# A change to a kernel

A Trainium2 kernel in Tile. Each change is traced through the code before it is run; then its result is given, and at the end why.

## The inputs

From the reference program:

~~~python
D_MODEL = 1024
BATCH = 1
SEQ = 512
DEPTH = 1
A_HEADS = 8
A_KV_HEADS = 2
A_HEAD_DIM = 64
WINDOW = 128
BLOCK = 128
B_HEADS = 8
B_NOPE_DIM = 64
B_ROPE_DIM = 32
B_V_DIM = 64
B_Q_RANK = 768
B_KV_RANK = 256
ROPE_THETA = 10000.0
N_GROUPS = 4
EXPERTS_PER_GROUP = 8
N_EXPERTS = N_GROUPS * EXPERTS_PER_GROUP
EXPERT_FF = 256
TOP_K_IN_GROUP = 2
LN_EPS = 1e-5
RMS_EPS = 1e-6
DEEPNORM_ALPHA = (2 * DEPTH) ** 0.25
DEEPNORM_BETA = (8 * DEPTH) ** -0.25
A_Q_COLS = A_HEADS * A_HEAD_DIM
A_KV_COLS = A_KV_HEADS * A_HEAD_DIM
A_WIDTH = A_HEADS * A_HEAD_DIM
B_WIDTH = B_HEADS * B_V_DIM
MIX_WIDTH = A_WIDTH + B_WIDTH
IN_SPLITS = (A_Q_COLS,
             A_Q_COLS + A_KV_COLS,
             A_Q_COLS + 2 * A_KV_COLS,
             A_Q_COLS + 2 * A_KV_COLS + B_Q_RANK,
             A_Q_COLS + 2 * A_KV_COLS + B_Q_RANK + B_KV_RANK)
IN_COLS = A_Q_COLS + 2 * A_KV_COLS + B_Q_RANK + B_KV_RANK + B_ROPE_DIM
NEG_BIG = -1e30
_drawn_inputs = setup_inputs
def setup_inputs(seed: int = 0) -> dict:
    key = jax.random.key(seed)
    ks = jax.random.split(key, 26)
    L, D = DEPTH, D_MODEL
    f32 = jnp.float32
    def nrm(k, shape, scale):
        return jax.random.normal(k, shape, f32) * scale
    offs = jax.random.randint(ks[1], (BATCH, 1), 0, 4096, dtype=jnp.int32)
    positions = jnp.arange(SEQ, dtype=jnp.int32)[None, :] + offs
    return {
        "x": nrm(ks[0], (BATCH, SEQ, D), 1.0),
        "positions": positions,
        "ln_emb_g": 1.0 + nrm(ks[2], (D,), 0.02),
        "ln_emb_b": nrm(ks[3], (D,), 0.02),
        "w_in": nrm(ks[4], (L, D, IN_COLS), D ** -0.5),
        "a_sink": nrm(ks[5], (L, A_HEADS), 1.0),
        "q_a_norm_g": 1.0 + nrm(ks[6], (L, B_Q_RANK), 0.02),
        "w_q_b": nrm(ks[7], (L, B_Q_RANK, B_HEADS * (B_NOPE_DIM + B_ROPE_DIM)), B_Q_RANK ** -0.5),
        "kv_a_norm_g": 1.0 + nrm(ks[8], (L, B_KV_RANK), 0.02),
        "w_kv_b": nrm(ks[9], (L, B_KV_RANK, B_HEADS * (B_NOPE_DIM + B_V_DIM)), B_KV_RANK ** -0.5),
        "out_norm_a_g": 1.0 + nrm(ks[10], (L, A_WIDTH), 0.02),
        "out_norm_b_g": 1.0 + nrm(ks[11], (L, B_WIDTH), 0.02),
        "w_out": nrm(ks[12], (L, MIX_WIDTH, D), MIX_WIDTH ** -0.5 * DEEPNORM_BETA),
        "ln_attn_g": 1.0 + nrm(ks[13], (L, D), 0.02),
        "ln_attn_b": nrm(ks[14], (L, D), 0.02),
        "w_group": nrm(ks[15], (L, D, N_GROUPS), D ** -0.5),
        "b_group": nrm(ks[16], (L, N_GROUPS), 0.01),
        "w_expert": nrm(ks[17], (L, D, N_EXPERTS), D ** -0.5),
        "b_expert": nrm(ks[18], (L, N_EXPERTS), 0.01),
        "w_gate": nrm(ks[19], (L, N_EXPERTS, D, EXPERT_FF), D ** -0.5),
        "w_up": nrm(ks[20], (L, N_EXPERTS, D, EXPERT_FF), D ** -0.5),
        "w_down": nrm(ks[21], (L, N_EXPERTS, EXPERT_FF, D), EXPERT_FF ** -0.5 * DEEPNORM_BETA),
        "ln_ffn_g": 1.0 + nrm(ks[22], (L, D), 0.02),
        "ln_ffn_b": nrm(ks[23], (L, D), 0.02),
    }
def setup_inputs(seed=0):
    import zlib
    import numpy as np
    out = dict(_drawn_inputs(seed))
    spreads = {}
    factors = {'a_sink': 8.0,
     'q_a_norm_g': 5.322,
     'kv_a_norm_g': 4.053,
     'out_norm_a_g': 42.89,
     'out_norm_b_g': 45.474,
     'b_group': 27.894,
     'b_expert': 8.0,
     'ln_ffn_g': 22.529,
     'ln_ffn_b': 23.212}
    for name, (base, spread) in spreads.items():
        noise = np.random.default_rng([zlib.crc32(name.encode()), seed]).standard_normal(out[name].shape)
        drawn = base * np.exp(spread * noise) if base else spread * noise
        out[name] = __import__('jax').numpy.asarray(drawn.astype(out[name].dtype))
    for name, factor in factors.items():
        out[name] = (out[name] * factor).astype(out[name].dtype)
    return out
~~~

## The kernel

This version passes the check below. Parts that the changes do not touch are left out, as marked.

~~~python
from collections import deque
from contextlib import ExitStack
import numpy as np
import concourse.bass as bass
import concourse.bacc as bacc
import concourse.tile as tile
from concourse.bass import ds
from concourse import mybir
from concourse.bass_utils import run_bass_kernel_spmd
F32 = mybir.dt.float32
F32R = mybir.dt.float32r
BF16 = mybir.dt.bfloat16
I32 = mybir.dt.int32
U32 = mybir.dt.uint32
AF = mybir.ActivationFunctionType
ALU = mybir.AluOpType
AX = mybir.AxisListType
P = 128
S = 512
D = 1024
NT = S // P
NK = D // P
H = 8
NE = 32
FF = 256
CAP = 64
NCOMB = 2
LN_EPS = 1e-5
RMS_EPS = 1e-6
ALPHA = 2.0 ** 0.25
BIG = 1e30
C_ID = 0
C_IOTA = C_ID + 128
C_TOK = C_IOTA + CAP
C_DESC = C_TOK + NT
C_CAPS = C_DESC + NE
C_KEEP = C_CAPS + 7
C_MASK = C_KEEP
C_TRI = C_MASK + 384
C_INVA = C_TRI + 128
C_INVB = C_INVA + 32
C_N = C_INVB + 16
# ... lines 43 to 58 left out
def f32v(ap):
    return ap.bitcast(F32)
def build(tc, A, out, dbg=None):
    nc = tc.nc
    V, SC, PO, PE, SY = nc.vector, nc.scalar, nc.gpsimd, nc.tensor, nc.sync
    top = ExitStack()
    def pool(stack, name, bufs=1, side="left", space=None):
        if space is None:
            return stack.enter_context(tc.tile_pool(name=name, bufs=bufs, side=side, reuse_waits="tile"))
        return stack.enter_context(tc.tile_pool(name=name, bufs=bufs, space=space, reuse_waits="tile"))
    def dump(name, ap):
        if dbg is not None and name in dbg:
            SY.dma_start(out=dbg[name], in_=ap)
    yd = nc.dram_tensor("moe_rows", (2 * S, D), F32, kind="Internal").ap()
    side = deque()
    def tick(width=1):
        for g in list(side)[:width]:
            try:
                next(g)
            except StopIteration:
                side.remove(g)
    with top:
# ... lines 81 to 83 left out
        z = [hp.tile([P, D], F32, name=f"z{t}") for t in range(NT)]
        Mb = [hp.tile([P, NE], BF16, name=f"Mb{t}") for t in range(NT)]
        cnti = hp.tile([P, NE // 2 + 1], I32, name="cnti")
        cmb = [hp.tile([P, NE, 3], F32R, name=f"cmb{t}") for t in range(NT)]
        posm = [hp.tile([P, NE], F32, name=f"posm{t}") for t in range(NT)]
        m1 = pool(top, "m1")
        qall = m1.tile([P, NT, H, P], F32R, name="qall", tag="gu2")
        kall = m1.tile([P, 2, 2, S], F32R, name="kall", tag="dn2")
        vas = ExitStack()
        vap = pool(vas, "va")
        va0 = vap.tile([P, NT, P], F32, name="va0")
# ... lines 95 to 101 left out
        cst = cp.tile([P, C_KEEP], F32, name="cst")
        xs = []
        def load_x(t):
            x_ = lp.tile([P, D], F32, name="xt", bufs=3)
            for i in range(2):
                SY.dma_start(out=x_[:, 512 * i:512 * i + 512], in_=A["x"][0, t * P:(t + 1) * P, 512 * i:512 * i + 512])
            xs.append(x_)
        def bvec(pl, src, n, name):
            t = pl.tile([P, n], F32, name=name)
            SY.dma_start(out=t, in_=src.partition_broadcast(P))
            return t
# ... lines 113 to 116 left out
        def chunk_load(pieces):
            n = sum(w for _, w in pieces)
            hs = []
            for kk in range(2):
                wf = wp.tile([P, 4, 512], F32, name="wf", bufs=2)
# ... lines 122 to 127 left out
                wh = wp.tile([P, 4, 512], F32R, name="wh", bufs=2)
                wl = wp.tile([P, 4, 512], F32R, name="wl", bufs=2)
# ... lines 130 to 132 left out
        ident = cst[:, C_ID:C_ID + P]
# ... lines 134 to 137 left out
        mhalf = cp.tile([P, 4], F32, name="mhalf")
        V.memset(mhalf, -0.5)
        def rsqrt(dst, src, mul, eps, post=None):
            n = dst.shape[-1]
            t = small.tile([P, n], F32, name="rsq_t")
            V.tensor_scalar(t, src, mul, eps, ALU.mult, ALU.add)
            if post is None:
                PO.tensor_tensor(dst, t, mhalf[:, :n], ALU.pow)
            else:
                t2 = small.tile([P, n], F32, name="rsq_t2")
                PO.tensor_tensor(t2, t, mhalf[:, :n], ALU.pow)
                V.tensor_scalar(dst, t2, post, None, ALU.mult)
        def ln_stats(src):
            st = small.tile([P, 2, 6], F32, name="ln_st")
            for i in range(2):
                V.bn_stats(st[:, i, :], src[:, 512 * i:512 * i + 512])
            mv = small.tile([P, 2], F32, name="ln_mv")
            V.bn_aggr(mv, st.rearrange("p a b -> p (a b)"))
            rs = small.tile([P, 1], F32, name="ln_rs")
            rsqrt(rs, mv[:, 1:2], 1.0, LN_EPS)
            return mv, rs
        def layer_norm(src, dst, g, b, tmp, parts=1):
            mv, rs = ln_stats(src)
            w = D // parts
            for i in range(parts):
                sl = slice(w * i, w * i + w)
                V.scalar_tensor_tensor(tmp[:, sl], src[:, sl], mv[:, 0:1], g[:, sl], ALU.subtract, ALU.mult)
                V.scalar_tensor_tensor(dst[:, sl], tmp[:, sl], rs, b[:, sl], ALU.mult, ALU.add)
        def split(src, hi, lo, ev=None):
            SC.copy(hi, src)
            (ev or V).tensor_tensor(lo, src, f32v(hi), ALU.subtract)
        def mm3(ps, ah, al, bh, bl, first, last):
            PE.matmul(ps, ah, bh, start=first, stop=False)
            PE.matmul(ps, ah, bl, start=False, stop=False)
            PE.matmul(ps, al, bh, start=False, stop=last)
        ps = pool(top, "ps", bufs=1, space=bass.MemoryType.PSUM)
        def pmm():
            return ps.tile([P, 512], F32, name="pmm", bufs=2)
        def pwo():
            return ps.tile([P, 512], F32, name="pwo", bufs=2)
        def ptr(dt=F32):
            return ps.tile([P, 512], dt, name="ptr", bufs=2)
        def pac():
            return ps.tile([P, 512], F32, name="pac", bufs=1)
        over = []
        def psd(kind):
            tag = {"sum": "pwo", "turn": "ptr" if over else "psd", "logit": "pac" if over else "psd"}.get(kind, "psd")
            return ps.tile([P, 512], F32, name="psd", tag=tag, bufs=2 if tag in ("ptr", "pwo") else 1)
        flip = [0]
        def pproj():
            flip[0] += 1
            return pwo() if flip[0] % 2 else pmm()
        hth = hpl.tile([P, NK, S], F32R, name="hth")
        htl = hpl.tile([P, NK, S], F32R, name="htl")
        chunks = []
        for t in range(NT):
# ... lines 194 to 197 left out
            tmp = lp.tile([P, D], F32, name="lnt")
# ... lines 199 to 212 left out
        cst2 = tp.tile([P, C_N - C_INVA], F32, name="cst2")
        SY.dma_start(out=cst2, in_=A["cst"][:, C_INVA:])
        posi = tp.tile([P, NT], I32, name="posi")
        SY.dma_start(out=posi, in_=A["positions"][0].rearrange("(t p) -> p t", p=P))
        posf = tp.tile([P, NT], F32, name="posf")
        V.tensor_copy(posf, posi)
        NF = 48
        ang = tp.tile([P, NT, NF], F32, name="ang")
# ... lines 221 to 223 left out
        kf = tp.tile([P, NT, NF], F32, name="kf")
        MAGIC = 12582912.0
# ... lines 226 to 234 left out
        hpi = tp.tile([P, 1], F32, name="hpi")
        V.memset(hpi, float(np.pi / 2))
        sn = tp.tile([P, NT, NF], F32, name="sn")
        cs = tp.tile([P, NT, NF], F32, name="cs")
        SC.activation(sn, ang, AF.Sin)
        V.scalar_tensor_tensor(ang, ang, -1.0, ang, ALU.mult, ALU.max)
        SC.activation(cs, ang, AF.Sin, bias=hpi, scale=-1.0)
        def rope_tab(o, n, mul, nm):
            ct = cqp.tile([P, NT, 2, n], F32, name=f"ct{nm}")
            st = cqp.tile([P, NT, 2, n], F32, name=f"st{nm}")
            for j in range(2):
                V.tensor_scalar(ct[:, :, j, :], cs[:, :, o:o + n], mul, None, ALU.mult)
                V.tensor_scalar(st[:, :, j, :], sn[:, :, o:o + n], mul if j else -mul, None, ALU.mult)
            return ct, st
# ... lines 249 to 251 left out
        def rope(dst, src, tab, t, nh, n, scr, scale=None):
            ct, st = tab
            w = 2 * n
            t1 = scr.tile([P, nh, w], F32, name="rp1")
            t2 = scr.tile([P, nh, w], F32, name="rp2")
# ... lines 257 to 272 left out
        rbias = cp.tile([P, 36], F32, name="rbias")
        SY.dma_start(out=rbias[:, 0:4], in_=A["b_group"][0].partition_broadcast(P))
        SY.dma_start(out=rbias[:, 4:36], in_=A["b_expert"][0].partition_broadcast(P))
        gq = cp.tile([P, 6], F32, name="gq")
        gkv = cp.tile([P, 2], F32, name="gkv")
        goa = cp.tile([P, 4], F32, name="goa")
        gob = cp.tile([P, 4], F32, name="gob")
# ... lines 280 to 283 left out
        identr = cqp.tile([P, P], F32R, name="identr")
        V.tensor_copy(identr, ident)
        zr = tp.tile([P, D], F32, name="zr")
# ... lines 287 to 290 left out
        cth = cqp.tile([P, 8, S], F32R, name="cth")
        ctl = cqp.tile([P, 8, S], F32R, name="ctl")
        ssq = [cqp.tile([P, 4], F32, name=f"ssq{t}") for t in range(NT)]
        rq = [cqp.tile([P, 2], F32, name=f"rq{t}") for t in range(NT)]
        krr = [cqp.tile([P, 32], F32, name=f"krr{t}") for t in range(NT)]
# ... lines 296 to 298 left out
        def chunk(ch):
            n, hs = ch
            for t in range(NT):
                pp = pproj()
                for k in range(NK):
                    wh, wl = hs[k // 4]
                    mm3(pp[:, :n], hth[:, k, t * P:(t + 1) * P], htl[:, k, t * P:(t + 1) * P],
                        wh[:, k % 4, :n], wl[:, k % 4, :n], k == 0, k == NK - 1)
                yield t, pp
        def low_rank(t, pp, kk):
            cq_ = scr.tile([P, 512], F32, name="cqt")
            SC.copy(cq_, pp)
            pt = ptr()
            for k in range(4):
                PE.transpose(pt[:, k * P:(k + 1) * P], cq_[:, k * P:(k + 1) * P], ident)
            o = (slice(None), slice(4 * kk, 4 * kk + 4), slice(t * P, (t + 1) * P))
            split(pt.rearrange("p (a b) -> p a b", a=4), cth[o], ctl[o])
        for t, pp in chunk(chunks[0]):
            jk = scr.tile([P, 512], BF16, name="junk")
            SC.activation(jk, pp, AF.Square, accum_out=ssq[t][:, 0:1])
            low_rank(t, pp, 0)
        for t, pp in chunk(chunk_load([(1280, 512)])):
            for j in range(2):
                jk = scr.tile([P, 512], BF16, name="junk")
# ... lines 323 to 328 left out
        for t, pp in chunk(chunk_load([(1792, 32), (512, 256)])):
            rope(krr[t].unsqueeze(1), pp[:, 0:32].unsqueeze(1), tabb, t, 1, 16, scr)
            kr_ = scr.tile([P, 2, 64], F32, name="kar")
            rope(kr_, pp[:, 32:160].rearrange("p (a b) -> p a b", a=2), tabk, t, 2, 32, scr)
            SC.copy(va0[:, t], pp[:, 160:288])
            k2 = scr.tile([P, 2, 2, 2, 64], F32R, name="ka2")
# ... lines 335 to 338 left out
            for i in range(4):
                PE.transpose(pt[:, i * P:(i + 1) * P],
                             k2[:, i // 2, i % 2].rearrange("p a b -> p (a b)"), identr)
            SC.copy(kah[:, :, t * P:(t + 1) * P],
                    f32v(pt[:, 0:256]).rearrange("p (a b) -> p a b", a=2))
            V.tensor_copy(kal[:, :, t * P:(t + 1) * P],
                          f32v(pt[:, 256:512]).rearrange("p (a b) -> p a b", a=2))
        for t, pp in chunk(chunk_load([(0, 512)])):
            qr_ = scr.tile([P, H, 64], F32, name="qar")
            rope(qr_, pp.rearrange("p (a b) -> p a b", a=H), tabq, t, H, 32, scr)
            q2 = scr.tile([P, H, 2, 64], F32R, name="qa2")
            split(qr_, q2[:, :, 0, :], q2[:, :, 1, :])
            for hh in range(2):
                pt = ptr(F32R)
                for i in range(4):
                    PE.transpose(pt[:, i * P:(i + 1) * P],
                                 q2[:, 4 * hh + i].rearrange("p a b -> p (a b)"), identr)
                (SC.copy if hh else V.tensor_copy)(
                    qa[t][:, 4 * hh:4 * hh + 4, :], f32v(pt).rearrange("p (a b) -> p a b", a=4))
        p1.close()
        bst = ExitStack()
        bp = pool(bst, "bkv")
        kth = bp.tile([96, H, S], F32R, name="kth")
        ktl = bp.tile([96, H, S], F32R, name="ktl")
        qth = bp.tile([96, H, S], F32R, name="qth")
        qtl = bp.tile([96, H, S], F32R, name="qtl")
        vb = [bp.tile([P, H, 64], F32, name=f"vb{t}") for t in range(NT)]
# ... lines 366 to 368 left out
        def wprep(dram, g, nk, c0, n):
            hi = w2.tile([P, 6, 384], F32R, name="w2h", bufs=1)
            lo = w2.tile([P, 6, 384], F32R, name="w2l", bufs=1)
            hi, lo = [x_.rearrange("p a b -> p (a b)")[:, :nk * n]
                      .rearrange("p (a b) -> p a b", a=nk) for x_ in (hi, lo)]
            for k in range(nk):
                wf = w2.tile([P, 512], F32, name="wf2", bufs=3)
                SY.dma_start(out=wf[:, :n], in_=dram[k * P:(k + 1) * P, c0:c0 + n])
                SC.activation(hi[:, k, :], wf[:, :n], AF.Copy, scale=g[:, k:k + 1])
                V.scalar_tensor_tensor(lo[:, k, :], wf[:, :n], g[:, k:k + 1], f32v(hi[:, k, :]),
                                       ALU.mult, ALU.subtract)
            return hi, lo
        def heads(src, hi, lo, c, t):
            pt = ptr()
            for i in range(4):
                PE.transpose(pt[:96, i * P:(i + 1) * P], src[:, i, :], ident)
            o = (slice(None), slice(4 * c, 4 * c + 4), slice(t * P, (t + 1) * P))
            split(pt[:96].rearrange("p (a b) -> p a b", a=4), hi[o], lo[o])
        for c in range(2):
            wh, wl = wprep(A["w_kv_b"][0], gkv, 2, 512 * c, 512)
            for t in range(NT):
                ts_ = slice(t * P, (t + 1) * P)
                kt_ = scr.tile([P, 4, 96], F32, name="ktok")
# ... lines 392 to 401 left out
        for c in range(2):
            wh, wl = wprep(A["w_q_b"][0], gq, 6, 384 * c, 384)
            for t in range(NT):
                ts_ = slice(t * P, (t + 1) * P)
                qt_ = scr.tile([P, 4, 96], F32, name="qtok")
# ... lines 407 to 417 left out
        woh = m2.tile([P, 4, D], F32R, name="wobh", tag="h2h")
        wol = m2.tile([P, 4, D], F32R, name="wobl", tag="gu0")
# ... lines 420 to 423 left out
        va = scr.tile([P, NT, P], F32, name="va", bufs=1)
        PO.tensor_copy(va, va0)
        mask = scr.tile([P, 384], F32, name="mask", bufs=1)
        SY.dma_start(out=mask, in_=A["cst"][:, C_MASK:C_MASK + 384])
        def wout(hi, lo, r0, g, stage):
            for k in range(4):
                wf = stage(k)
                SY.dma_start(out=wf, in_=A["w_out"][0, r0 + k * P:r0 + (k + 1) * P, :])
                SC.activation(hi[:, k, :], wf, AF.Copy, scale=g[:, k:k + 1])
                V.scalar_tensor_tensor(lo[:, k, :], wf, g[:, k:k + 1], f32v(hi[:, k, :]), ALU.mult, ALU.subtract)
            return hi, lo
        def finish(t, po, wo):
            woh, wol = wo
            oh = fin.tile([P, 4, P], F32R, name="aoh", bufs=2)
            ol = fin.tile([P, 4, P], F32R, name="aol", bufs=2)
            split(po.rearrange("p (a b) -> p a b", a=4), oh, ol)
            sq = fin.tile([P, 4, P], F32, name="asq")
            SC.activation(sq.rearrange("p a b -> p (a b)"), po, AF.Square)
            s1 = fin.tile([P, P], F32, name="asum")
            V.tensor_reduce(s1, sq.rearrange("p a b -> p b a"), AX.X, ALU.add)
            yield
            for c in range(2):
                pp = pwo()
                for k in range(4):
                    mm3(pp, oh[:, k, :], ol[:, k, :], woh[:, k, 512 * c:512 * c + 512],
                        wol[:, k, 512 * c:512 * c + 512], k == 0, k == 3)
                    if k == 1:
                        if c == 0:
                            sp = psd("sum")
                            PE.matmul(sp[:, 0:1], s1, iota1[:, 0:1], start=True, stop=True)
                            rr = small.tile([P, 1], F32, name="rr")
                            rsqrt(rr, sp[:, 0:1], 1.0 / 512, RMS_EPS)
# ... lines 456 to 459 left out
        def normed(pr, den, n, eng):
            rc = small.tile([P, 1], F32, name="rc")
            V.reciprocal(rc, den)
            eng.tensor_scalar(pr[:, :n], pr[:, :n], rc, None, ALU.mult)
            return pr
        def scores_b(t, h):
            sp = pmm()
            ts_ = slice(t * P, (t + 1) * P)
            mm3(sp, qth[:, h, ts_], qtl[:, h, ts_], kth[:, h, :], ktl[:, h, :], True, True)
            nm = small.tile([P, 1], F32, name="bnm")
            V.tensor_reduce(nm, sp, AX.X, ALU.max, negate=True)
            pr = scr.tile([P, S + 1], F32, name="pr", bufs=3)
            den = small.tile([P, 1], F32, name="den")
            SC.activation(pr[:, :S], sp, AF.Exp, bias=nm, accum_out=den)
            return normed(pr, den, S, V if h % 2 else PO)
        def scores_a(t, h):
            k0, k1 = max(0, t - 1), min(NT, t + 2)
            nk = (k1 - k0) * P
            mo = P if t == 0 else 0
            g = h // 4
            sp = pmm()
            PE.matmul(sp[:, :nk], qa[t][:, h, :], kah[:, g, k0 * P:k1 * P], start=True, stop=False)
            PE.matmul(sp[:, :nk], qa[t][:, h, :], kal[:, g, k0 * P:k1 * P], start=False, stop=True)
            sm = scr.tile([P, 385], F32, name="sm", bufs=2)
            nm = small.tile([P, 1], F32, name="anm")
            V.tensor_tensor_reduce(sm[:, :nk], sp[:, :nk], mask[:, mo:mo + nk], 1.0,
                                   nsink[:, h:h + 1], ALU.add, ALU.min, nm)
            PO.tensor_copy(sm[:, nk:nk + 1], nsink[:, h:h + 1])
            pr = scr.tile([P, S + 1], F32, name="pr", bufs=3)
            den = small.tile([P, 1], F32, name="den")
            SC.activation(pr[:, :nk + 1], sm[:, :nk + 1], AF.Exp, bias=nm, scale=-1.0, accum_out=den)
            return normed(pr, den, nk, V)
        def probs_t(pr, n, ev):
            pt = ptr()
            for k in range(n):
                PE.transpose(pt[:, k * P:(k + 1) * P], pr[:, k * P:(k + 1) * P], ident)
            pT = scr.tile([P, S], F32, name="pT", bufs=3)
            ev(pT[:, :n * P], pt[:, :n * P])
            return pT
        def attend(units, done, hook=lambda i: None, width=lambda i: 1, boost=lambda i: ExitStack(), evs=(SC.copy, V.tensor_copy)):
            prs, pts = {}, {}
            n = len(units)
            for i in range(n + 3):
                with boost(i):
# ... lines 504 to 508 left out
                    if i >= 4 and i % 2 == 0:
                        (t, h0, _, vfn, k0, nk), h1 = units[i - 4], units[i - 3][1]
                        if h0 == 0:
                            po = pac()
                        pp = pts.pop(i - 4), pts.pop(i - 3)
                        for k in range(nk):
# ... lines 515 to 521 left out
        wob = wout(woh, wol, 512, gob, lambda k: bp.tile([P, D], F32, name="wfo", bufs=2))
        attend([(t, h, scores_b, lambda k, h: vb[k][:, h, :], 0, NT) for t in range(NT) for h in range(H)],
               lambda t, po: side.append(finish(t, po, wob)))
        bst.close()
        vas.close()
        m4 = pool(top, "m4")
        m6 = pool(top, "m6")
        pieces = {0: (m2, m3), 1: (m4, m4), 2: (m1, m1), 3: (m6, m6)}
        def src(w, e):
            w = w[0, ds(e, 1)] if not isinstance(e, int) else w[0, e:e + 1]
            return w.rearrange("o (p k) f -> p (o k) f", p=P)
        def load_gu(e, slot):
            gu = pieces[slot][0].tile([P, 2, 8, FF], F32, name=f"w_gu{slot}", tag=f"gu{slot}")
            for k, nm in enumerate(("w_gate", "w_up")):
                SY.dma_start(out=gu[:, k], in_=src(A[nm], e))
            return gu
        def load_dn(e, slot):
            dn = pieces[slot][1].tile([P, 2, D], F32, name=f"w_dn{slot}", tag=f"dn{slot}")
            SY.dma_start(out=dn, in_=src(A["w_down"], e))
            return dn
        def load_pair(e0, slots):
            gu1 = load_gu(e0 + 1, slots[1])
            dn0, dn1 = [load_dn(e0 + i, slots[i]) for i in range(2)]
            gu0 = load_gu(e0, slots[0])
            return (gu0, dn0), (gu1, dn1)
        als = ExitStack()
        rp_ = pool(ats, "route", side="right")
        wop = pool(als, "woa")
        woah = wop.tile([P, 4, D], F32R, name="woah")
        woal = wop.tile([P, 4, D], F32R, name="woal")
        wf3 = m6.tile([P, 4, D], F32, name="wf3", tag="gu3")
        woa = wout(woah, woal, 0, goa, lambda k: wf3[:, k])
        lngb = m6.tile([P, 2, D], F32, name="lngb", tag="dn3")
        for i, nm in enumerate(("ln_attn_g", "ln_attn_b")):
            SY.dma_start(out=lngb[:, i], in_=A[nm][0].partition_broadcast(P))
        lg2, lb2 = lngb[:, 0], lngb[:, 1]
        wr = rp_.tile([P, NK, 36], F32, name="wr")
        SY.dma_start(out=wr[:, :, 0:4], in_=A["w_group"][0].rearrange("(k p) g -> p k g", p=P))
        SY.dma_start(out=wr[:, :, 4:36], in_=A["w_expert"][0].rearrange("(k p) g -> p k g", p=P))
        trif = rp_.tile([P, P], F32, name="trif")
        SY.dma_start(out=trif, in_=A["cst"][:, C_TRI:C_TRI + P])
        tri = rp_.tile([P, P], BF16, name="tri")
        V.tensor_copy(tri, trif)
        onesb = rp_.tile([P, P], BF16, name="onesb")
        V.memset(onesb, 1.0)
        def rt_(n, nm):
            return rp_.tile([P, n], F32, name=nm, bufs=2)
        def first(vals, n, mx, nm, other=None):
            c_ = rt_(n, f"fc{n}")
            V.scalar_tensor_tensor(c_, vals, mx, desc[:, NE - n:], ALU.is_equal, ALU.mult)
            m_ = rt_(1, f"fm{n}")
            V.tensor_reduce(m_, c_, AX.X, ALU.max)
            o_ = rt_(n, nm)
            if other is None:
                V.tensor_scalar(o_, c_, m_, None, ALU.is_equal)
            else:
                V.tensor_scalar(o_, c_, m_, other, ALU.is_lt, ALU.mult)
            return o_
        h2 = {}
        sel0, wk = [], []
        wait = 3
        def count(t):
            pc = psd("count")
            for u in range(t):
                PE.matmul(pc[:, 0:NE], onesb, Mb[u], start=(u == 0), stop=False)
            PE.matmul(pc[:, 0:NE], tri, Mb[t], start=(t == 0), stop=True)
            V.scalar_tensor_tensor(posm[t], pc[:, 0:NE], 1.0, Mb[t], ALU.add, ALU.mult)
        def finish_a(t, po):
            yield from finish(t, po, woa)
            if t == NT - 1:
                als.close()
                wk.append(pool(top, "work2", bufs=2))
            if t == 0:
                h2["h"] = m2.tile([P, NT, D], F32R, name="h2hi", tag="h2h")
            last = t == NT - 1
            dump(f"za{t}", z[t])
            mv, rs = ln_stats(z[t])
            if last:
                zt, hT = [[wk[0].tile([P, 512], F32, name=nm, tag="xT", bufs=8) for _ in range(2)] for nm in ("zt", "h2T")]
            else:
                zt = rp_.tile([P, 2, 512], F32, name="zt", bufs=1)
                hT = rp_.tile([P, 2, 512], F32, name="h2T", bufs=1)
                zt, hT = [[x_[:, i] for i in range(2)] for x_ in (zt, hT)]
            if t == 0:
                nb = small.tile([P, 1], F32, name="ln_nb")
                V.scalar_tensor_tensor(nb, mv[:, 0:1], -1.0, rs, ALU.mult, ALU.mult)
            for i in range(2):
                sl = slice(512 * i, 512 * i + 512)
                if t == 0:
                    SC.activation(zt[i], z[t][:, sl], AF.Identity, scale=rs, bias=nb)
                    V.tensor_tensor(zt[i], zt[i], lg2[:, sl], ALU.mult)
                    PO.tensor_tensor(zt[i], zt[i], lb2[:, sl], ALU.add)
                else:
                    V.scalar_tensor_tensor(zt[i], z[t][:, sl], mv[:, 0:1], lg2[:, sl], ALU.subtract, ALU.mult)
                    V.scalar_tensor_tensor(zt[i], zt[i], rs, lb2[:, sl], ALU.mult, ALU.add)
            h2l[t] = hp.tile([P, D], F32R, name=f"h2l{t}", tag=f"z{t}")
            for _ in range(wait):
                yield
            for i in range(2):
                pt = psd("turn")
                for k in range(4):
                    PE.transpose(pt[:, k * P:(k + 1) * P], zt[i][:, k * P:(k + 1) * P], ident)
                (V.tensor_copy if last and i else SC.copy)(hT[i], pt)
            for i in range(2):
                sl = slice(512 * i, 512 * i + 512)
                hh = h2["h"][:, t, sl]
                SC.copy(hh, zt[i])
                PO.tensor_tensor(h2l[t][:, sl], zt[i], f32v(hh), ALU.subtract)
            yield
            pl = psd("logit")
            for k in range(NK):
                PE.matmul(pl[:, 0:36], hT[k // 4][:, k % 4 * P:k % 4 * P + P], wr[:, k, :], start=(k == 0), stop=(k == NK - 1))
            lgt = rp_.tile([P, 36], F32, name="lgt", bufs=2)
            V.tensor_tensor(lgt, pl[:, 0:36], rbias, ALU.add)
            yield
            gl, el = lgt[:, 0:4], lgt[:, 4:36]
            gm = rt_(1, "gm")
            V.tensor_reduce(gm, gl, AX.X, ALU.max)
            G = first(gl, 4, gm, "G", -BIG)
# ... lines 641 to 645 left out
            mi = rp_.tile([P, 8], U32, name="mi", bufs=2)
# ... lines 647 to 664 left out
            SC.activation(e2, e2, AF.Exp)
            dn = rt_(1, "dn")
            V.scalar_tensor_tensor(dn, e2, 1.0, gs_, ALU.add, ALU.mult)
            w2 = rt_(2, "w2")
            V.reciprocal(w2[:, 0:1], dn)
            V.tensor_tensor(w2[:, 1:2], w2[:, 0:1], e2, ALU.mult)
            V.tensor_scalar(M2, iota1[:, :NE], mf[:, 1:2], None, ALU.is_equal)
            V.scalar_tensor_tensor(cmb[t][:, :, 0], M2, 512.0, toks[:, t:t + 1].to_broadcast([P, NE]),
                                   ALU.mult, ALU.add)
            wc = rt_(NE, "wc")
            V.tensor_scalar(wc, M1, w2[:, 0:1], None, ALU.mult)
            V.scalar_tensor_tensor(wc, M2, w2[:, 1:2], wc, ALU.mult, ALU.add)
            V.tensor_copy(cmb[t][:, :, 1], wc)
            V.tensor_tensor(cmb[t][:, :, 2], wc, f32v(cmb[t])[:, :, 1], ALU.subtract)
            if last:
                pn = psd("count")
# ... lines 681 to 684 left out
                ge_ = rp_.tile([P, NE // 2, 7], F32, name="pge", bufs=1)
# ... lines 686 to 691 left out
        def select(pos):
            sel = []
            for t in range(NT):
                n = pos[t].shape[-1]
                sl = wk[0].tile([P, 4, CAP], F32R, name="sel", bufs=8)
                V.tensor_tensor(sl[:, :n], pos[t].unsqueeze(2).to_broadcast([P, n, CAP]),
                                iota1.unsqueeze(1).to_broadcast([P, n, CAP]), ALU.is_equal)
                sel.append(sl.rearrange("p a b -> p (a b)")[:, :n * CAP])
            return sel
        def select_two(p):
            return select([posm[t][:, 2 * p:2 * p + 4] for t in range(NT)])
        def gather_first(sel, xT):
            pgs = [ps.tile([P, 2, 4 * CAP], F32, name="pg0", tag=tg, bufs=2) for tg in ("pmm", "pmm", "pwo", "pwo")]
            for ts in (range(NT - 1), (NT - 1,)):
                for j2, pg in enumerate(pgs):
                    for jj in range(2):
                        j = 2 * j2 + jj
                        for t in ts:
                            PE.matmul(pg[:, jj], h2["h"][:, t, j::8], sel[t], start=(t == 0 and jj == 0), stop=False)
                            PE.matmul(pg[:, jj], h2l[t][:, j::8], sel[t], start=False, stop=(t == NT - 1 and jj == 1))
            for j2, pg in enumerate(pgs):
                x_ = wk[0].tile([P, 2, 4 * CAP], F32, name="xT", bufs=8)
                (SC.copy if j2 % 2 else V.tensor_copy)(x_, pg)
                xT.append(x_)
        h2l = {}
        units = []
        for t in range(NT):
            k0, k1 = max(0, t - 1), min(NT, t + 2)
            units += [(t, h, scores_a, lambda k, h: va[:, k, 64 * (h // 4):64 * (h // 4) + 64], k0, k1 - k0)
                      for h in range(H)]
        def hook(i):
            if i == 12:
                h2["w0"] = load_pair(0, (0, 1))
                h2["gu3"] = load_gu(3, 3)
        attend(units, lambda t, po: side.append(finish_a(t, po)), hook, lambda i: 2,
               lambda i: tc.high_priority(200), (SC.copy, SC.copy))
        over.append(1)
        while side:
            tick(4)
# ... lines 731 to 734 left out
        m7 = pool(top, "m7", side="right")
        pieces.update({4: (m7, m7), 5: (m5, m5)})
        RING = 6
        def gather(sel, xT):
            n = sel[0].shape[-1]
            for j2 in range(4):
                x_ = wk[0].tile([P, 2, 4 * CAP], F32, name="xT", bufs=8)
                pg = ps.tile([P, 2, 4 * CAP], F32, name="p_g", tag="pmm", bufs=2)
                for jj in range(2):
                    j = 2 * j2 + jj
                    for t in range(NT):
                        PE.matmul(pg[:, jj, :n], h2["h"][:, t, j::8], sel[t], start=(t == 0), stop=False)
                        PE.matmul(pg[:, jj, :n], h2l[t][:, j::8], sel[t], start=False, stop=(t == NT - 1))
                (SC.copy if j2 % 2 else V.tensor_copy)(x_[:, :, :n], pg[:, :, :n])
                xT.append(x_)
                yield
        def places(sel, cm):
            pi = ps.tile([P, 512], F32, name="p_i", tag="psd", bufs=1)
            for t in range(NT):
                PE.matmul(pi[:, 0:6], sel[t], cm[t].rearrange("p a b -> p (a b)"), start=(t == 0), stop=(t == NT - 1))
            pis = wk[0].tile([P, 6], F32, name="pis", bufs=2)
            V.tensor_copy(pis, pi[:, 0:6])
            row = wk[0].tile([P, 1], F32, name="row", bufs=3)
            wsl = wk[0].tile([P, 1], F32, name="wsl", bufs=3)
            for i in range(2):
                hs = slice(64 * i, 64 * i + 64)
                V.tensor_copy(row[hs], pis[hs, 3 * i:3 * i + 1])
                V.tensor_tensor(wsl[hs], pis[hs, 3 * i + 1:3 * i + 2], pis[hs, 3 * i + 2:3 * i + 3], ALU.add)
            return row, wsl
        def rows(row):
            idx = wk[0].tile([P, 1], I32, name="idx", bufs=6)
            tt = wk[0].tile([P, 1], F32, name="idt", bufs=3)
            V.tensor_scalar(tt, row, 0.0, 4096.0, ALU.is_equal, ALU.mult)
            V.scalar_tensor_tensor(idx, row, -1.0, tt, ALU.add, ALU.add)
            return idx
        def hidden(xT, ws, q=0, meanwhile=lambda i: None):
            pg = ps.tile([P, 2, FF], F32, name="p_gu", tag="ptr", bufs=2)
            for j in range(8):
                for i in range(2):
                    PE.matmul(pg[64 * i:64 * i + 64], xT[j // 2][:, j % 2, 64 * (2 * q + i):64 * (2 * q + i) + 64],
                              ws[i][0][:, :, j, :], start=(j == 0), stop=(j == 7))
            hid = wk[0].tile([P, FF], F32, name="hid", bufs=1)
            SC.activation(hid, pg[:, 0, :], AF.Silu)
            V.tensor_tensor(hid, hid, pg[:, 1, :], ALU.mult)
            meanwhile(0)
            pt = ps.tile([P, 4, P], F32, name="p_t", tag="pac", bufs=1)
            for j in range(2):
                PE.transpose(pt[:, j, :], hid[:, j::2], ident)
            hT = wk[0].tile([P, 2, P], F32, name="hidT", bufs=1)
            V.tensor_copy(hT, pt[:, :2])
            meanwhile(1)
            return hT
        def down(hT, ws, put):
            for n in range(2):
                py = ps.tile([P, 512], F32, name="p_y", tag="pwo", bufs=2)
                for j in range(2):
                    for i in range(2):
                        PE.matmul(py[64 * i:64 * i + 64, :], hT[:, j, 64 * i:64 * i + 64],
                                  ws[i][1][:, j, 512 * n:512 * n + 512], start=(j == 0), stop=(j == 1))
                put(slice(512 * n, 512 * n + 512), py)
        def scatter(hT, ws, place, slot):
            y = pieces[slot][0].tile([P, D], F32, name="y", tag=f"gu{slot}")
            row, wsl = place
            idx = rows(row)
            def put(sl, py):
                if sl.start:
                    SC.mul(y[:, sl], py, wsl)
                else:
                    V.tensor_scalar(y[:, sl], py, wsl, None, ALU.mult)
            down(hT, ws, put)
            PO.indirect_dma_start(out=yd, out_offset=bass.IndirectOffsetOnAxis(ap=idx[:, :1], axis=0),
                                  in_=y, in_offset=None, bounds_check=2 * S - 1, oob_is_err=False)
        def slots(p):
            return (2 * p) % RING, (2 * p + 1) % RING
        NP = NE // 2
        ND = NP - NCOMB
        gu2, dn2 = load_gu(2, 2), load_dn(2, 2)
        gu5, dn5 = load_gu(5, 5), load_dn(5, 5)
        dn3 = load_dn(3, 3)
        dn4, gu4 = load_dn(4, 4), load_gu(4, 4)
        ws = {0: h2["w0"], 1: ((gu2, dn2), (h2["gu3"], dn3)), 2: ((gu4, dn4), (gu5, dn5))}
        with tc.manual_schedule(engines={PE.engine}):
            sel, xT = sel0, xT0
            for p in range(ND):
                q = p % 2
                if q == 0:
                    if p:
                        sel, xT = nsel, nxT
                    nsel, nxT = select_two(p + 2), []
                    g = gather(nsel, nxT)
                pl = places([s_[:, P * q:P * q + P] for s_ in sel], [cmb[t][:, 2 * p:2 * p + 2] for t in range(NT)])
                hT = hidden(xT, ws[p], q, lambda i: next(g))
                scatter(hT, ws[p], pl, slots(p)[0])
                if p + 3 < NP:
                    ws[p + 3] = load_pair(2 * p + 6, slots(p + 3))
        free = slots(ND - 1)
        nmax = nc.values_load(cnti[0:1, NP:NP + 1], min_val=0, max_val=S // CAP)
        with tc.If(nmax > 0):
            with tc.For_i(0, NP) as p_:
                more = nc.values_load(cnti[0:1, ds(p_, 1)], min_val=0, max_val=S // CAP)
                off = wk[0].tile([P, 1], F32, name="off", bufs=1)
                V.memset(off, 0.0)
                with tc.For_i(0, more) as r_:
                    V.tensor_scalar(off, off, float(CAP), None, ALU.add)
                    pos2, cmb2 = [], []
                    for t in range(NT):
                        a_ = wk[0].tile([P, 2], F32, name=f"pos2{t}", bufs=1)
                        V.tensor_copy(a_, posm[t][:, ds(p_ * 2, 2)])
                        V.tensor_scalar(a_, a_, off, None, ALU.subtract)
                        b_ = wk[0].tile([P, 2, 3], F32R, name=f"cmb2{t}", bufs=1)
                        V.tensor_copy(b_, f32v(cmb[t])[:, ds(p_ * 2, 2)])
                        pos2.append(a_)
                        cmb2.append(b_)
                    sel2 = select(pos2)
                    xT2 = []
                    for _ in gather(sel2, xT2):
                        pass
                    w_ = load_pair(p_ * 2, free)
                    scatter(hidden(xT2, w_), w_, places(sel2, cmb2), free[0])
        def ring(slot, part, shape, dt, nm):
            pl = pieces[slot][0 if part == "gu" else 1]
            return pl.tile(shape, dt, name=nm, tag=f"{part}{slot}")
        top.enter_context(tc.manual_schedule(engines={V.engine, SC.engine, SY.engine, PE.engine, PO.engine}))
        s0, s1 = free
        rows0 = ring(s0, "gu", [P, NT, D], F32, "rows0")
        rows1 = ring(s1, "gu", [P, NT, D], F32, "rows1")
        gb = ring(s0, "dn", [P, 2, D], F32, "gb3")
        for t in range(NT):
            for k, r in enumerate((rows0, rows1)):
                SY.dma_start(out=r[:, t], in_=yd[S * k + t * P:S * k + (t + 1) * P, :])
            if t == 0:
                for i, nm in enumerate(("ln_ffn_g", "ln_ffn_b")):
                    SY.dma_start(out=gb[:, i], in_=A[nm][0].partition_broadcast(P))
        ids = wk[0].tile([P, 4, P], F32R, name="ids", tag="xT", bufs=8)
        idr, iah, ial = [ids[:, i] for i in range(3)]
        V.tensor_copy(idr, ident)
        V.tensor_scalar(iah, ident, ALPHA, None, ALU.mult)
        V.scalar_tensor_tensor(ial, ident, ALPHA, f32v(iah), ALU.mult, ALU.subtract)
        def last_places(p, sel):
            se = [s_[:, P * (p % 2):P * (p % 2) + P] for s_ in sel]
            wsl = places(se, [cmb[t][:, 2 * p:2 * p + 2] for t in range(NT)])[1]
            pt = ps.tile([P, S], F32R, name="p_t", tag="pac", bufs=1)
            for t in range(NT):
                PE.transpose(pt[:, t * P:(t + 1) * P], se[t], idr)
            sT = wk[0].tile([P, S], F32R, name="sT", tag="xT", bufs=8)
            SC.copy(sT, f32v(pt))
            return sT, wsl
        def weighted(p, place, hT, y2):
            wsl = place[1]
            def put(sl, py):
                n = sl.start // 512
                SC.activation(y2[0][n], py, AF.Copy, scale=wsl)
                V.scalar_tensor_tensor(y2[1][n], py, wsl, f32v(y2[0][n]), ALU.mult, ALU.subtract)
            down(hT, ws[p], put)
            return place[0], y2
        def halves(t):
            return [[t[:, k, 512 * n:512 * n + 512] for n in range(2)] for k in range(2)]
        parts = []
        pzs = {}
        tags = {(0, 0): "pmm", (0, 1): "pmm", (1, 0): "psd", (1, 1): "ptr", (2, 0): "ptr", (2, 1): "pac",
                (3, 0): "pwo", (3, 1): "pwo"}
        def pz_res(t, n):
            tg = tags[t, n]
            pzs[t, n] = ps.tile([P, 512], F32, name="pz", tag=tg, bufs=1 if tg in ("psd", "pac") else 2)
            sl = slice(512 * n, 512 * n + 512)
            for k, (a_, b_) in enumerate(((iah, h2["h"][:, t]), (iah, h2l[t]), (ial, h2["h"][:, t]))):
                PE.matmul(pzs[t, n], a_, b_[:, sl], start=(k == 0), stop=False)
        def pz_part(t, n, i, last=False):
            sT, y2 = parts[i]
            for k in range(2):
                PE.matmul(pzs[t, n], sT[:, t * P:(t + 1) * P], y2[k][n], start=False, stop=last and k == 1)
        early = ((0, 0), (0, 1), (1, 0))
        sel, xT = nsel, nxT
        pls = [last_places(ND, sel), last_places(ND + 1, sel)]
        hT = hidden(xT, ws[ND], 0, lambda i: pz_res(*early[i]))
        y2 = ring(slots(ND)[0], "gu", [P, 2, D], F32R, "y2")
        parts.append(weighted(ND, pls[0], hT, halves(y2)))
        def meanwhile(i):
            if i:
                return
            pz_res(*early[2])
            for tn in early:
                pz_part(*tn, 0)
        hT = hidden(xT, ws[ND + 1], 1, meanwhile)
        y2 = ring(slots(ND + 1)[0], "gu", [P, 2, D], F32R, "y2")
        pz_res(1, 1)
        pz_part(1, 1, 0)
        parts.append(weighted(ND + 1, pls[1], hT, halves(y2)))
        for t in range(NT):
            for n in range(2):
# ... lines 925 to 934 left out
        st = [[small.tile([P, n], F32, name=f"st{t}{i}", bufs=1) for i, n in enumerate((2, 1, 1, 1, 1))] for t in range(NT)]
        for i in range(NT + 2):
            if i < NT:
                sm, nm, sq, rs, nb = st[i]
                for n in range(2):
                    rw = rows0[:, i, 512 * n:512 * n + 512]
                    V.tensor_tensor_reduce(rw, pzs[i, n], rw, 1.0, 0.0, ALU.add, ALU.add, sm[:, n:n + 1])
                V.tensor_scalar(nm, sm[:, 0:1], sm[:, 1:2], -1.0 / D, ALU.add, ALU.mult)
                jk = wk[0].tile([P, D], BF16, name="jk", tag="xT", bufs=8)
                SC.activation(jk, rows0[:, i], AF.Square, bias=nm, accum_out=sq)
            if 1 <= i <= NT:
                t = i - 1
                sm, nm, sq, rs, nb = st[t]
                rsqrt(rs, sq, 1.0 / D, LN_EPS)
                PO.tensor_tensor(nb, nm, rs, ALU.mult)
                for n in range(2):
                    sl = slice(512 * n, 512 * n + 512)
                    SC.activation(rows1[:, t, sl], rows0[:, t, sl], AF.Identity, scale=rs, bias=nb)
            if 2 <= i:
                t = i - 2
                for n in range(2):
                    sl = slice(512 * n, 512 * n + 512)
                    V.tensor_tensor(rows1[:, t, sl], rows1[:, t, sl], gb[:, 0, sl], ALU.mult)
                    (V if t == NT - 1 or n else PO).tensor_tensor(rows1[:, t, sl], rows1[:, t, sl], gb[:, 1, sl], ALU.add)
                    SY.dma_start(out=out[0, t * P:(t + 1) * P, sl], in_=rows1[:, t, sl])
_INS = ["x", "positions", "ln_emb_g", "ln_emb_b", "w_in", "a_sink", "q_a_norm_g", "w_q_b", "kv_a_norm_g", "w_kv_b",
        "out_norm_a_g", "out_norm_b_g", "w_out", "ln_attn_g", "ln_attn_b", "w_group", "b_group", "w_expert",
        "b_expert", "w_gate", "w_up", "w_down", "ln_ffn_g", "ln_ffn_b"]
def kernel(**inputs):
    nc = bacc.Bacc("TRN2", target_bir_lowering=False, num_devices=1)
    arrays, aps = {}, {}
    for name in _INS:
        a = np.ascontiguousarray(inputs[name])
        arrays[f"in_{name}"] = a
        aps[name] = nc.dram_tensor(f"in_{name}", a.shape, mybir.dt.from_np(a.dtype), kind="ExternalInput").ap()
    c = shape_constants()
    arrays["cst"] = c
    aps["cst"] = nc.dram_tensor("cst", c.shape, F32, kind="ExternalInput").ap()
    out = nc.dram_tensor("out", (1, S, D), F32, kind="ExternalOutput").ap()
# ... lines 974 to 978 left out
~~~

## The check

Each version is built for the chip and then run in the instruction-level simulator with its race detector on. The run must end, and the outputs must be finite and agree with the reference within bounds. A version can fail by a data race, a semaphore race, a deadlock, NaN or inf, wrong values, a read of memory that it has not written, or a refusal by the build. The simulator fills memory that was never written with NaN and refuses most reads of bytes that still belong to an earlier tile. Tile gives a tile its slot at its first write; tiles of one tag take their slots in the order in which the code first writes them, while other ready work may be reordered; a deadlock over slots is found when the kernel is built. The race detector takes semaphore waits and drains, with what follows from them, as order. Queue order serves between TensorE's matmuls and transposes, except in the row-tile case below; on another engine it does not order a compute instruction's write after an earlier compute instruction's read, whatever the distance. It also counts as data races, when nothing orders them, two engines on one PSUM bank and 32-partition quadrant, reads included; two matmuls from different row tiles of one tiling mode into one bank and quadrant; and two Pool instructions in which different Q7 cores both read or both write the same 16 partitions, the cores being counted from each operand's start partition. A wait on an engine's compute instruction covers its earlier compute instructions. Most reads of SBUF or PSUM bytes last written under another tensor's name are refused, padding included.

## Change 1, to the kernel above

~~~diff
--- before.py
+++ after.py
@@ -540,9 +540,8 @@
             SY.dma_start(out=dn, in_=src(A["w_down"], e))
             return dn
         def load_pair(e0, slots):
-            gu1 = load_gu(e0 + 1, slots[1])
+            gu0, gu1 = [load_gu(e0 + i, slots[i]) for i in range(2)]
             dn0, dn1 = [load_dn(e0 + i, slots[i]) for i in range(2)]
-            gu0 = load_gu(e0, slots[0])
             return (gu0, dn0), (gu1, dn1)
         als = ExitStack()
         rp_ = pool(ats, "route", side="right")
@@ -597,7 +596,7 @@
             dump(f"za{t}", z[t])
             mv, rs = ln_stats(z[t])
             if last:
-                zt, hT = [[wk[0].tile([P, 512], F32, name=nm, tag="xT", bufs=8) for _ in range(2)] for nm in ("zt", "h2T")]
+                zt, hT = [[wk[0].tile([P, 512], F32, name=nm, tag="xT", bufs=6) for _ in range(2)] for nm in ("zt", "h2T")]
             else:
                 zt = rp_.tile([P, 2, 512], F32, name="zt", bufs=1)
                 hT = rp_.tile([P, 2, 512], F32, name="h2T", bufs=1)
@@ -710,7 +709,7 @@
                             PE.matmul(pg[:, jj], h2["h"][:, t, j::8], sel[t], start=(t == 0 and jj == 0), stop=False)
                             PE.matmul(pg[:, jj], h2l[t][:, j::8], sel[t], start=False, stop=(t == NT - 1 and jj == 1))
             for j2, pg in enumerate(pgs):
-                x_ = wk[0].tile([P, 2, 4 * CAP], F32, name="xT", bufs=8)
+                x_ = wk[0].tile([P, 2, 4 * CAP], F32, name="xT", bufs=6)
                 (SC.copy if j2 % 2 else V.tensor_copy)(x_, pg)
                 xT.append(x_)
         h2l = {}
@@ -738,14 +737,17 @@
         def gather(sel, xT):
             n = sel[0].shape[-1]
             for j2 in range(4):
-                x_ = wk[0].tile([P, 2, 4 * CAP], F32, name="xT", bufs=8)
+                if j2 * n % (4 * CAP) == 0:
+                    xw = wk[0].tile([P, 2, 4 * CAP], F32, name="xT", bufs=6)
+                o = j2 * n % (4 * CAP)
+                x_ = xw[:, :, o:o + n]
                 pg = ps.tile([P, 2, 4 * CAP], F32, name="p_g", tag="pmm", bufs=2)
                 for jj in range(2):
                     j = 2 * j2 + jj
                     for t in range(NT):
                         PE.matmul(pg[:, jj, :n], h2["h"][:, t, j::8], sel[t], start=(t == 0), stop=False)
                         PE.matmul(pg[:, jj, :n], h2l[t][:, j::8], sel[t], start=False, stop=(t == NT - 1))
-                (SC.copy if j2 % 2 else V.tensor_copy)(x_[:, :, :n], pg[:, :, :n])
+                (SC.copy if j2 % 2 else V.tensor_copy)(x_, pg[:, :, :n])
                 xT.append(x_)
                 yield
         def places(sel, cm):
@@ -792,8 +794,8 @@
                         PE.matmul(py[64 * i:64 * i + 64, :], hT[:, j, 64 * i:64 * i + 64],
                                   ws[i][1][:, j, 512 * n:512 * n + 512], start=(j == 0), stop=(j == 1))
                 put(slice(512 * n, 512 * n + 512), py)
-        def scatter(hT, ws, place, slot):
-            y = pieces[slot][0].tile([P, D], F32, name="y", tag=f"gu{slot}")
+        def scatter(hT, ws, place):
+            y = wk[0].tile([P, D], F32, name="y", bufs=1)
             row, wsl = place
             idx = rows(row)
             def put(sl, py):
@@ -822,9 +824,13 @@
                         sel, xT = nsel, nxT
                     nsel, nxT = select_two(p + 2), []
                     g = gather(nsel, nxT)
-                pl = places([s_[:, P * q:P * q + P] for s_ in sel], [cmb[t][:, 2 * p:2 * p + 2] for t in range(NT)])
-                hT = hidden(xT, ws[p], q, lambda i: next(g))
-                scatter(hT, ws[p], pl, slots(p)[0])
+                pl = []
+                def meanwhile(i):
+                    next(g)
+                    if i == 0:
+                        pl.append(places([s_[:, P * q:P * q + P] for s_ in sel], [cmb[t][:, 2 * p:2 * p + 2] for t in range(NT)]))
+                hT = hidden(xT, ws[p], q, meanwhile)
+                scatter(hT, ws[p], pl[0])
                 if p + 3 < NP:
                     ws[p + 3] = load_pair(2 * p + 6, slots(p + 3))
         free = slots(ND - 1)
@@ -850,7 +856,7 @@
                     for _ in gather(sel2, xT2):
                         pass
                     w_ = load_pair(p_ * 2, free)
-                    scatter(hidden(xT2, w_), w_, places(sel2, cmb2), free[0])
+                    scatter(hidden(xT2, w_), w_, places(sel2, cmb2))
         def ring(slot, part, shape, dt, nm):
             pl = pieces[slot][0 if part == "gu" else 1]
             return pl.tile(shape, dt, name=nm, tag=f"{part}{slot}")
@@ -865,19 +871,18 @@
             if t == 0:
                 for i, nm in enumerate(("ln_ffn_g", "ln_ffn_b")):
                     SY.dma_start(out=gb[:, i], in_=A[nm][0].partition_broadcast(P))
-        ids = wk[0].tile([P, 4, P], F32R, name="ids", tag="xT", bufs=8)
-        idr, iah, ial = [ids[:, i] for i in range(3)]
-        V.tensor_copy(idr, ident)
+        ids = ring(s1, "dn", [P, 2, P], F32R, "ids")
+        iah, ial = [ids[:, i] for i in range(2)]
         V.tensor_scalar(iah, ident, ALPHA, None, ALU.mult)
         V.scalar_tensor_tensor(ial, ident, ALPHA, f32v(iah), ALU.mult, ALU.subtract)
         def last_places(p, sel):
             se = [s_[:, P * (p % 2):P * (p % 2) + P] for s_ in sel]
             wsl = places(se, [cmb[t][:, 2 * p:2 * p + 2] for t in range(NT)])[1]
-            pt = ps.tile([P, S], F32R, name="p_t", tag="pac", bufs=1)
+            pt = ps.tile([P, S], F32, name="p_t", tag="pac", bufs=1)
             for t in range(NT):
-                PE.transpose(pt[:, t * P:(t + 1) * P], se[t], idr)
-            sT = wk[0].tile([P, S], F32R, name="sT", tag="xT", bufs=8)
-            SC.copy(sT, f32v(pt))
+                PE.transpose(pt[:, t * P:(t + 1) * P], f32v(se[t]), ident)
+            sT = wk[0].tile([P, S], F32R, name="sT", tag="xT", bufs=6)
+            SC.copy(sT, pt)
             return sT, wsl
         def weighted(p, place, hT, y2):
             wsl = place[1]
@@ -940,7 +945,7 @@
                     rw = rows0[:, i, 512 * n:512 * n + 512]
                     V.tensor_tensor_reduce(rw, pzs[i, n], rw, 1.0, 0.0, ALU.add, ALU.add, sm[:, n:n + 1])
                 V.tensor_scalar(nm, sm[:, 0:1], sm[:, 1:2], -1.0 / D, ALU.add, ALU.mult)
-                jk = wk[0].tile([P, D], BF16, name="jk", tag="xT", bufs=8)
+                jk = wk[0].tile([P, D], BF16, name="jk", tag="xT", bufs=6)
                 SC.activation(jk, rows0[:, i], AF.Square, bias=nm, accum_out=sq)
             if 1 <= i <= NT:
                 t = i - 1
~~~

### Trace

1. The diff, in its order.
 - `load_pair` now issues gu0, gu1, dn0, dn1 instead of gu1, dn0, dn1, gu0; tags `gu*` and `dn*` are as before.
 - Tag `xT` goes from 8 to 6 buffers in `finish_a`, `gather_first`, `gather`, `last_places` and `jk`.
 - `gather` packs narrow results (n = 128) two to a tile `xw`; `x_` becomes a view.
 - `scatter` takes `y` from `wk[0]` with one buffer, not from `gu{slot}`.
 - `places` in the main loop moves into `meanwhile(0)` of `hidden`, after `next(g)`.
 - `ids` moves to tag `dn{s1}`, shrinks to `[P, 2, P]` and loses `idr`.
 - `last_places` transposes in F32 with `ident`, into an F32 PSUM tile.

2. Space. An `xT` tile is 2*256*4 = 2048 bytes per partition, and `zt`, `sT` (512*4) and `jk` (1024*2) are 2048 as well. Eight slots were 16384 bytes, six are 12288. `y` is 1024*4 = 4096. The sum is 16384 again, in the same pool `work2`. `ids` takes 2*128*4 = 1024 bytes in a dn slot of 2*1024*4 = 8192. Nothing grows.

3. Does the `load_pair` order create a cycle? At i == 12 the gu0 load takes the slot of `wobl` (tag `gu0`), so its DMA waits for the matmuls that read `wol`. The old text put that load last in the same call, with only three weight loads before it, so its place against the traced readers is unchanged. Those readers need weights loaded long before, none of gu1, dn0 or dn1. In the main loop, for p = 0, slots(3) = (0, 1) = slots(0): gu0 and gu1 wait for the `hidden(0)` matmuls, dn0 and dn1 for `down`, all emitted earlier. The order gu, then dn, also follows the order in which the slots fall free.

4. Do six slots suffice at the start? `finish_a` for t = 3 writes zt0, zt1, hT0, hT1. `gather_first` adds four tiles, the last two of which need old slots. Taken oldest first, these are zt0 and zt1. Their readers are the transposes, `SC.copy(hh, zt[i])` and the Pool subtraction that writes `h2l[3]`. Each `pg` in `gather_first` needs `h2l[3]`, so its evacuation follows those reads in data as well. The call itself is not printed, but it cannot consume `h2l[3]` usefully before that.

5. Main loop, by hand, slots numbered 0 to 5 in turn. Group 0 holds 4, 5, 0, 1. At p = 0, the two `next(g)` calls write group 2's first two tiles to 2 and 3, left by hT0 and hT1, whose logit matmuls are past. At p = 1, `hidden` first emits all 8*2 matmuls reading group 0, then `meanwhile(0)` writes slot 4 and `meanwhile(1)` slot 5. Those are group 0's tiles, and their last readers are just before on TensorE. Could a PE instruction wait on a later one? The gather matmuls fill `pmm`; the copy into the slot waits for hidden's matmuls, earlier in manual PE order. No cycle.

6. A middle trip, p = 6: group 6 sits in 4, 5, 0, 1, group 8 begins in 2, 3 (group 4's last two, dead after p = 5), and p = 7 puts the rest in 4, 5 after its reads. Last trip, p = 13: group 14 is complete in 2, 3, 4, 5, and 0, 1 are free. The generator is advanced four times per group and yields four times, so no StopIteration.

7. The conditional loop. Group 14 stays live through it, leaving two slots. Would four narrow tiles fit? They would not, but n = 2*64 = 128 gives j2*n = 0, 128, 256, 384, and modulo 256 that is 0, 128, 0, 128. Two `xw` tiles are made. j2 = 0 is written by VectorE at columns 0:128, j2 = 1 by ScalarE at 128:256, and the same for the second tile. `hidden` with q = 0 reads columns 0:64 and 64:128 of each view, all written. 4 + 2 = 6 exactly.

8. The tail. `last_places` twice writes `sT` twice beside group 14: 4 + 2 = 6 again. `ids` would have been the seventh; it has left the tag. `parts` keeps both `sT` alive to the last `pz_part`. The four `jk` tiles come after `hidden(ND + 1)`, which is group 14's last reader, so four slots are free for them.

9. The moved `places`. It captures `sel`, `q`, `p` and `pl` of the current trip and is called within it, so the indices are right: for p = 3, q = 1, columns 128:256 of group 2. Tag `sel` has 8 slots. At p = 2 `select_two(4)` reuses group 0's four, last read by `places` for p = 1, now inside `hidden(1)` but still before. `pl[0]` is filled at i = 0, before `scatter`. The `psd` tile has one slot and is freed by `V.tensor_copy(pis, ...)`, which needs nothing later on PE.

10. `y` with one buffer. VectorE writes 0:512, ScalarE 512:1024, the indirect DMA reads all. The next trip's first write waits for the release of the previous `y`, which includes that DMA's completion. The DMA needs `idx` and both halves of `y`. `y` no longer holds back the gu load, which is no hazard since the bytes differ.

11. Did the old slot sharing supply order for `yd`? `rows0` in gu2 used to follow pair 13's `y` in that slot, hence its scatter. That wait is gone. The read `in_=yd[...]` follows writes `out=yd` by indirect DMA on the same DRAM tensor, and access history gives the read-after-write wait. The initial rows at the left-out lines near `zr`, and scatters into yd, lean on that same tracking. The Trainium skill's DMA page says same-queue DMAs are not ordered, so the completion wait carries this.

12. `ids` in the dn slot. free = slots(13) = (26 % 6, 27 % 6) = (2, 3), so the tag is dn3 in m6. Former readers are `down` of pair 13 and of the conditional loop, all earlier on PE; `gb` uses dn2. VectorE writes both 128-column blocks before any `pz_res` read, so no padding is read. No remaining printed line uses `idr`.

13. F32 transposes. `f32v(se[t])` and `ident` are both F32, and output `pt` is F32 as a transpose needs. [128, 512] F32 is 2048 bytes, one bank. The values are 0 and 1, exact either way, and `SC.copy` writes them as F32R, legal for the later matmul.

14. Weighing. No certain fault appears. The riskiest access is the sixth-slot reuse of `xT`: it closes at p = 1 because hidden's matmul loop precedes `meanwhile(0)`, and in the conditional because `if j2 * n % (4 * CAP) == 0` makes only two tiles. The remaining doubt is the `yd` ordering in step 11 and any `xT` use in unprinted lines. The forecast is a pass.

Verdict before the run: it passes the check (chance of passing: 87 in 100).

### Result

The version passed the check.

## Why change 1 passed

A near version deadlocked:

~~~text
DeadlockException: Deadlock detected!
Tile xT_5549 (needed by I-5479, BassTileConditionalBlock from kernel.py::835) is waiting for a slot of tag 'xT' (without tag= or offset=, a tile's tag is its name) of pool 'work2' (bufs=6); only 4 of that tag's slots are held (by xT_5282, xT_5319, xT_5388, xT_5425), but this control-flow block can't start until as many are free as its body uses.
If the tiles on a line above must be live at the same time, raise bufs= for their tag or give some of them another tag.
  line 976, in kernel: with tile.TileContext(nc, schedule_with_timeline_sim=True) as tc:
~~~

From that version to this one:

~~~diff
--- before.py
+++ after.py
@@ -738,5 +738,8 @@
             n = sel[0].shape[-1]
             for j2 in range(4):
-                x_ = wk[0].tile([P, 2, 4 * CAP], F32, name="xT", bufs=6)
+                if j2 * n % (4 * CAP) == 0:
+                    xw = wk[0].tile([P, 2, 4 * CAP], F32, name="xT", bufs=6)
+                o = j2 * n % (4 * CAP)
+                x_ = xw[:, :, o:o + n]
                 pg = ps.tile([P, 2, 4 * CAP], F32, name="p_g", tag="pmm", bufs=2)
                 for jj in range(2):
@@ -745,5 +748,5 @@
                         PE.matmul(pg[:, jj, :n], h2["h"][:, t, j::8], sel[t], start=(t == 0), stop=False)
                         PE.matmul(pg[:, jj, :n], h2l[t][:, j::8], sel[t], start=False, stop=(t == NT - 1))
-                (SC.copy if j2 % 2 else V.tensor_copy)(x_[:, :, :n], pg[:, :, :n])
+                (SC.copy if j2 % 2 else V.tensor_copy)(x_, pg[:, :, :n])
                 xT.append(x_)
                 yield
~~~

Cutting `xT` to six slots could most easily have broken at `tc.If(nmax > 0)`. Group 14, gathered during p = 12 and 13, is still to be read by `hidden(xT, ws[ND], ...)` and `hidden(xT, ws[ND + 1], ...)`. Its four tiles therefore hold four slots across the block, and two are left.

The block calls `gather` on `select(pos2)`, where n = 2 * 64 = 128. The line `if j2 * n % (4 * CAP) == 0:` gives 0, 128, 0, 128, so a tile is made only at j2 = 0 and 2. Each `xw` takes two results, at columns 0:128 and 128:256. Two tiles fit in two slots. In the main loop n = 256, the remainder is always 0, and four full tiles are made as before.

The near version made a tile on every trip, four in all, with two slots free. Its message says so: four slots are held (`xT_5282`, `xT_5319`, `xT_5388`, `xT_5425`), and the block "can't start until as many are free as its body uses". That rule comes from the message. The message does not say which tiles the four are; group 14 is likely, since it alone is live there. The next readers of that group come after the block, so waiting could not free a slot.

On a chip. No chip run of this version is shown, and a pass in the simulator leaves that open.

The trace in hindsight. The forecast was right. Step 7 decided it: four narrow tiles would not fit beside group 14, two do, and the near version's message bears out the count of four held and two free.

Step 4 gives an incomplete reason where it says the evacuation in `gather_first` "follows those reads in data as well". The reads it lists include the transposes of `zt`; these feed `hT`, which `gather_first` does not read, but through the logits, `Mb[3]` and `posm` they reach `sel0`, which it does read. `h2l[3]` ties only the copy into `hh` and the Pool subtraction by data; the transposes are tied through `sel0`, and are covered by the slot's release as well.

The slot walk in steps 5 and 6 recounts correctly. Step 4 leaned on the unprinted call of `gather_first`, step 11 on left-out lines near `zr`. The pass settles, for the simulator, the open doubts about `yd` and unprinted `xT` uses.

To carry over. When a tag's `bufs` is cut, add the tiles live across each control-flow block to the slots of that tag its body uses, since the block cannot start until that many are free. That is not always every tile the body makes: `gather` makes four `p_g` tiles in this block on tag `pmm`, which has two slots, and the version passes.
